# A change to a kernel

A Trainium2 kernel in raw Bass. Each change is traced through the code before it is run; then its result is given, and at the end why.

## The inputs

From the reference program:

~~~python
D_MODEL = 1024
BATCH = 1
SEQ = 512
DEPTH = 1
N_MIXERS = 2
D_FF = 4 * D_MODEL
EPS = 1e-6
GLA_HEADS = 4
GLA_DK = D_MODEL // 2
GLA_DV = D_MODEL
GLA_HEAD_K = GLA_DK // GLA_HEADS
GLA_HEAD_V = GLA_DV // GLA_HEADS
GLA_GATE_RANK = 16
GLA_GATE_NORM = 16.0
GLA_CHUNK = 64
GLA_IN = 2 * GLA_DK + 2 * GLA_DV + GLA_GATE_RANK
FOX_HEADS = 16
FOX_HEAD_DIM = D_MODEL // FOX_HEADS
FOX_BLOCK = 128
FOX_IN = 3 * D_MODEL + FOX_HEADS + D_MODEL
GDN_HEAD_K = 128
GDN_HEAD_V = 128
GDN_HEADS = D_MODEL // GDN_HEAD_V
GDN_CONV = 4
GDN_CHUNK = 64
GDN_QK_DIM = GDN_HEADS * GDN_HEAD_K
GDN_V_DIM = GDN_HEADS * GDN_HEAD_V
GDN_CONV_DIM = 2 * GDN_QK_DIM + GDN_V_DIM
ATT_HEAD_DIM = 128
ATT_HEADS = D_MODEL // ATT_HEAD_DIM
ATT_KV_HEADS = 2
ATT_Q_DIM = ATT_HEADS * ATT_HEAD_DIM
ATT_KV_DIM = ATT_KV_HEADS * ATT_HEAD_DIM
IDX_HEADS = 8
IDX_DIM = 64
TOPK_MAX = 256
Q_BLOCK = 128
ROPE_THETA = 500000.0
ROPE_FRACTION = 4
D_FF_2 = 4 * D_MODEL
_drawn_inputs = setup_inputs
def setup_inputs(seed=0):
    out = dict(first_inputs(seed))
    for name, value in second_inputs(seed + 1).items():
        if name != "x":
            out[name + "_2"] = value
    return out
def setup_inputs(seed=0):
    import zlib
    import numpy as np
    out = dict(_drawn_inputs(seed))
    spreads = {}
    factors = {'norm_mix_g_2': 3.689,
     'gdn_norm_g_2': 7.784,
     'q_norm_g_2': 8.0,
     'k_norm_g_2': 8.0,
     'norm_mlp_g_2': 11.252}
    for name, (base, spread) in spreads.items():
        noise = np.random.default_rng([zlib.crc32(name.encode()), seed]).standard_normal(out[name].shape)
        drawn = base * np.exp(spread * noise) if base else spread * noise
        out[name] = __import__('jax').numpy.asarray(drawn.astype(out[name].dtype))
    for name, factor in factors.items():
        out[name] = (out[name] * factor).astype(out[name].dtype)
    return out
~~~

## The kernel

This version passes the check below. Parts that the changes do not touch are left out, as marked.

~~~python
from contextlib import ExitStack
import numpy as np
import concourse.bass as bass
from concourse import mybir
F32 = mybir.dt.float32
F32R = mybir.dt.float32r
U32 = mybir.dt.uint32
ALU = mybir.AluOpType
ACT = mybir.ActivationFunctionType
AX = mybir.AxisListType
P = 128
SEQ, D, DFF = 512, 1024, 4096
KT = D // P
TT = SEQ // P
# ... lines 15 to 22 left out
GDN_H = 8
# ... lines 24 to 26 left out
AQ0 = GB0 + GDN_H
AK0 = AQ0 + D
AV0 = AK0 + 256
IQ0 = AV0 + 256
# ... lines 31 to 33 left out
GTB0 = GTA0 + D
CONV = 4
ATT_H, ATT_KV = 8, 2
# ... lines 37 to 40 left out
BIG = 1.0e30
G_MIX0, G_FFN0, G_FINAL, G_MIX1, G_MLP1 = 0, 8, 16, 24, 32
G_BGK, G_ON, G_GDN, G_QN, G_KN = 40, 44, 46, 47, 48
N_GAIN = 49
def host_constants():
# ... lines 46 to 53 left out
    ident = np.eye(P, dtype=np.float32)
# ... lines 55 to 68 left out
    ca, sa, pa = rope(SEQ, 32, P)
# ... lines 70 to 75 left out
def build(nc, t, out, const_square, const_wide, upto=99):
    with ExitStack() as ctx:
# ... lines 78 to 89 left out
        raw = [sb(f"raw{b}", [P, KT, P]) for b in range(2)]
        w_hi = [sb(f"w_hi{b}", [P, KT, P], F32R) for b in range(2)]
        w_lo = [sb(f"w_lo{b}", [P, KT, P], F32R) for b in range(2)]
        h_hi, h_lo = sb("h_hi", [P, KT, SEQ], F32R), sb("h_lo", [P, KT, SEQ], F32R)
        m_hi, m_lo = sb("m_hi", [P, KT, SEQ], F32R), sb("m_lo", [P, KT, SEQ], F32R)
        x = sb("x", [P, KT, SEQ])
        ident = sb("ident", [P, P])
        masks = sb("masks", [P, LEVELS + 2, P])
        swap_a, swap_i = sb("swap_a", [P, P]), sb("swap_i", [P, P])
# ... lines 99 to 101 left out
        eps = sb("eps", [P, 1])
        arena = sb("arena", [P, 22400])
        at = [0]
        def take(*shape):
            n = int(np.prod(shape))
            v = arena[:, at[0]:at[0] + n]
            at[0] += n
            assert at[0] <= 22400, at[0]
            if len(shape) == 2:
                v = v.rearrange("p (a b) -> p a b", a=shape[0])
            if len(shape) == 3:
                v = v.rearrange("p (a b c) -> p a b c", a=shape[0], b=shape[1])
            return v
        bank = [ctx.enter_context(nc.psum_tensor(f"bank{i}", [P, SEQ], F32)) for i in range(8)]
        g_bank, b = bank[0:2], bank[2:8]
# ... lines 117 to 120 left out
        sems("piece_in w_hi_ready w_ready phase_done x_in params_in consts_in out_done")
        raw_in = [sem(f"raw_in{i}") for i in range(2)]
        mm_done = [sem(f"mm_done{i}") for i in range(2)]
        bank_free = [sem(f"bank_free{i}") for i in range(2)]
        pieces_sent = [0]
        class Panel:
            def __init__(self, base, per, h, u):
                self.par = (base + u) % 2
                self.n = base + u + per * h
                self.k = (base + u - self.par) // 2 + (per // 2) * h
                self.key = (base, per, h, u)
            def next(self):
                base, per, h, u = self.key
                return Panel(base, per, h, u + 1)
        def load(sp, q, pieces):
            sp.wait_ge(s["w_ready"], q.n + 1)
            for i, (src, c) in enumerate(pieces):
                if i == len(pieces) - 1:
                    if i:
                        sp.wait_ge(s["piece_in"], 16 * pieces_sent[0])
                    sp.dma_start(raw[q.par][:, :, c:c + src.shape[2]], src).then_inc(raw_in[q.par], 16)
                else:
                    sp.dma_start(raw[q.par][:, :, c:c + src.shape[2]], src).then_inc(s["piece_in"], 16)
                    pieces_sent[0] += 1
        def act_split(act, q):
            act.wait_ge(raw_in[q.par], 16 * (q.k + 1))
            act.wait_ge(mm_done[q.par], q.k + 1)
            act.copy(w_hi[q.par][:], raw[q.par][:]).then_inc(s["w_hi_ready"], 1)
        def dve_split(dve, q):
# ... lines 150 to 155 stand in the diff
            for k in range(KT):
                if ready is not None:
                    pe.wait_ge(ready, count + k + 1)
                pe.matmul(g_bank[q.par][:], w_hi[q.par][:, k], hi[:, k], start=(k == 0), stop=False)
                pe.matmul(g_bank[q.par][:], w_hi[q.par][:, k], lo[:, k], start=False, stop=False)
                last = pe.matmul(g_bank[q.par][:], w_lo[q.par][:, k], hi[:, k], start=False, stop=(k == KT - 1))
            last.then_inc(mm_done[q.par], 1)
        def wait_panel(eng, q):
            eng.wait_ge(mm_done[q.par], q.k + 2)
        N_GK = 0
        N_GLA = 1
        N_WO0 = N_GLA + 6 * GLA_H
# ... lines 168 to 175 stand in the diff
        def rows(w):
            return w.rearrange("(k p) c -> p k c", p=P)
        def fence(eng, p):
            eng.drain().then_inc(s["phase_done"], 1)
            eng.wait_ge(s["phase_done"], 4 * p)
        at[0] = 0
        x_tok = take(TT, D)
        par_rows = take(2, P)
        sems("x_t x_s memsets par_t par_s")
        def sp_start(sp):
            gain_rows = [("l0_norm_mix", G_MIX0, 8), ("l0_norm_ffn", G_FFN0, 8), ("final_norm", G_FINAL, 8),
                         ("norm_mix_g_2", G_MIX1, 8), ("norm_mlp_g_2", G_MLP1, 8), ("l0_b_gk", G_BGK, 4),
                         ("l0_g_onorm", G_ON, 2), ("gdn_norm_g_2", G_GDN, 1), ("q_norm_g_2", G_QN, 1),
# ... lines 189 to 191 left out
            sp.dma_start(ident[:], const_square[:, 0:P]).then_inc(s["x_in"], 16)
            load(sp, Panel(N_GK, 0, 0, 0), [(rows(t["l0_w_in"])[:, :, GLA_G0:GLA_G0 + 16], 0),
# ... lines 194 to 203 left out
            sp.dma_start(swap_a[:], const_square[:, c0 + 8 * P:c0 + 9 * P]).then_inc(s["consts_in"], 16)
            sp.dma_start(swap_i[:], const_square[:, c0 + 9 * P:c0 + 10 * P]).then_inc(s["consts_in"], 16)
        PARAM_DMAS = 11
        def pe_start(pe):
            pe.sem_inc(mm_done[0], 1)
            pe.sem_inc(mm_done[1], 1)
            pe.wait_ge(s["x_in"], 32)
            for k in range(KT):
                if k >= 2:
                    pe.wait_ge(s["x_s"], k - 1)
                for tt in range(TT):
                    last = pe.transpose(b[k % 2][:, tt * P:(tt + 1) * P], x_tok[:, tt, k * P:(k + 1) * P], ident[:])
                last.then_inc(s["x_t"], 1)
            pe.wait_ge(s["params_in"], 16 * PARAM_DMAS)
            pe.transpose(b[2][:, 0:N_GAIN], par_rows[0:N_GAIN, 0, :], ident[0:N_GAIN, 0:N_GAIN]).then_inc(s["par_t"], 1)
            n = CONV * 24
            pe.transpose(b[3][:, 0:n], par_rows[0:n, 1, :], ident[0:n, 0:n]).then_inc(s["par_t"], 1)
        def act_start(act):
            for k in range(KT):
                act.wait_ge(s["x_t"], k + 1)
                act.copy(x[:, k], b[k % 2][:]).then_inc(s["x_s"], 1)
            act.wait_ge(s["par_t"], 1)
            act.copy(gains[:], b[2][:, 0:N_GAIN]).then_inc(s["par_s"], 1)
            act.wait_ge(s["par_t"], 2)
            act.copy(conv_w[:], b[3][:, 0:CONV * 24]).then_inc(s["par_s"], 1)
        def dve_start(dve):
            dve.sem_inc(s["w_ready"], 2)
            dve.sem_inc(bank_free[0], 1)
            dve.sem_inc(bank_free[1], 1)
            dve.memset(ones[:], 1.0).then_inc(s["memsets"], 1)
            dve.memset(eps[:], EPS).then_inc(s["memsets"], 1)
# ... lines 235 to 247 left out
        def act_norm(act, nm, bufs):
            sq, acc, r, hb = bufs
            i = nm.i
            for k in range(KT):
                if k >= 2:
                    act.wait_ge(s["n_acc"], KT * i + k - 1)
                act.activation(sq[:, k % 2], x[:, k], ACT.Square).then_inc(s["n_sq"], 1)
            act.wait_ge(s["n_ss"], i + 1)
            act.activation(r, b[0][:], ACT.Ln, scale=1.0 / D, bias=eps[:]).then_inc(s["n_ln"], 1)
            act.wait_ge(s["n_ln"], i + 1)
            act.activation(r, r, ACT.Exp, scale=-0.5).then_inc(s["n_r"], 1)
            if nm.split:
                for k in range(KT):
                    act.wait_ge(s["n_h"], KT * i + k + 1)
                    act.copy(h_hi[:, k], hb[:, k % 2]).then_inc(s["n_hi"], 1)
        def dve_norm(dve, nm, bufs):
            sq, acc, r, hb = bufs
            i = nm.i
            for k in range(KT):
# ... lines 267 to 269 left out
                else:
                    dve.wait_ge(s["n_acc"], KT * i + k)
                    dve.tensor_tensor(acc, acc, sq[:, k % 2], ALU.add).then_inc(s["n_acc"], 1)
# ... lines 273 to 287 left out
        def dve_norm_lo(dve, nm, hb, k):
            dve.wait_ge(s["n_hi"], KT * nm.j + k + 1)
            dve.tensor_tensor(h_lo[:, k], hb[:, k % 2], h_hi[:, k].bitcast(F32), ALU.subtract).then_inc(s["h_ready"], 1)
# ... lines 291 to 321 left out
        gla_sems = sems("q_in k_in v_in vt_ps vt_sb tg gate_r arg_r ab_r ex_r mlev_r slev at_r eb_r qe_r kd_r kdt_ps kdt_sb "
# ... lines 323 to 346 left out
        def act_gates(act):
# ... lines 348 to 350 left out
            act.copy(gk_low[0:GLA_RANK, :], g_bank[q.par][0:GLA_RANK, :]).then_inc(s["gkl"], 1)
            for h in range(GLA_H):
# ... lines 353 to 355 left out
                act.activation(gt[:, h % 2], b[h % 2][:], ACT.Abs,
                               bias=gains[:, G_BGK + h:G_BGK + h + 1]).then_inc(s["ga"], 1)
                act.wait_ge(s["ga"], h + 1)
                act.activation(gt[:, h % 2], gt[:, h % 2], ACT.Exp, scale=-1.0).then_inc(s["ge"], 1)
                act.wait_ge(s["ge"], h + 1)
                act.activation(gt[:, h % 2], gt[:, h % 2], ACT.Ln, bias=1.0).then_inc(s["gl"], 1)
        def dve_gates(dve):
# ... lines 363 to 365 left out
            dve.sem_inc(bank_free[q.par], 1)
            dve.wait_ge(s["gk_in"], 32)
            for h in range(GLA_H):
                dve.wait_ge(s["ga"], h + 1)
                dve.tensor_scalar(arg[:, h % 2], b[h % 2][:], gains[:, G_BGK + h:G_BGK + h + 1], 0.0,
                                  ALU.add, ALU.min).then_inc(s["gm"], 1)
                dve.wait_ge(s["gm"], h + 1)
                dve.wait_ge(s["gl"], h + 1)
                dve.tensor_tensor(arg[:, h % 2], arg[:, h % 2], gt[:, h % 2], ALU.subtract).then_inc(s["gd"], 1)
                dve.wait_ge(s["gd"], h + 1)
                dve.tensor_tensor_scan(b_all[:, h], keep, arg[:, h % 2], 0.0, ALU.mult, ALU.add).then_inc(s["gscan"], 1)
                dve.wait_ge(s["gscan"], h + 1)
                dve.tensor_scalar(b_all[:, h], b_all[:, h], 1.0 / GLA_GATE_NORM, None, ALU.mult).then_inc(s["gbs"], 1)
            dve.sem_inc(s["gla_done"], 1)
# ... lines 380 to 386 left out
        def pe_part(pe, q, i):
            if i == 0:
                pe.wait_ge(s["w_ready"], q.n + 3)
                pe.wait_ge(bank_free[q.par], q.k + 1)
            for k in (2 * i, 2 * i + 1):
                pe.matmul(g_bank[q.par][:], w_hi[q.par][:, k], h_hi[:, k], start=(k == 0), stop=False)
                pe.matmul(g_bank[q.par][:], w_hi[q.par][:, k], h_lo[:, k], start=False, stop=False)
                last = pe.matmul(g_bank[q.par][:], w_lo[q.par][:, k], h_hi[:, k], start=False, stop=(k == KT - 1))
            if i == 3:
                last.then_inc(mm_done[q.par], 1)
        def pe_gla(pe):
            for u in range(6):
                pe_panel(pe, Panel(N_GLA, 12, 0, u), h_hi, h_lo)
            def body(hp2, e, front):
# ... lines 401 to 406 left out
                pe.wait_ge(s["q_in"], h + 1)
# ... lines 408 to 463 left out
        def act_gla(act):
# ... lines 465 to 497 left out
            def body(hp2, e, front):
                h = 2 * hp2 + e
                yb = head_in[e][:, 2:4]
                def q(u):
                    return Panel(N_GLA, 12, hp2, 6 * (e + 1) + u)
                if front:
                    act_split(act, q(1))
                decay(h, 2)
                for xh in range(2):
                    act.wait_ge(s["vt_ps"], 2 * h + xh + 1)
                    act.copy(v_tok[:, :, xh * P:(xh + 1) * P], tiles(b[4 + xh][:])).then_inc(s["vt_sb"], 1)
                decay(h, 3)
                if front:
                    q_evac(h + 1, e + 1, 0, q(0))
                    act_split(act, q(2))
                decay(h, 4)
                decay(h, 5)
                if front:
                    q_evac(h + 1, e + 1, 1, q(1))
                    act_split(act, q(3))
                decay(h, 6)
                if front:
                    act_split(act, q(4))
                act.wait_ge(s["kdt_ps"], h + 1)
                act.copy(kd_tok, tiles(b[2][:])).then_inc(s["kdt_sb"], 1)
                if front:
                    act_split(act, q(5))
                    q_evac(h + 1, e + 1, 4, q(4))
                    act_split(act, q(6))
                for xh in range(2):
                    act.wait_ge(s["o_ps"], 2 * h + xh + 1)
                    act.activation(osq[:, xh], b[2 + xh][:], ACT.Square).then_inc(s["osq_r"], 1)
                act.wait_ge(s["on_ps"], h + 1)
                act.activation(rb, b[4][:], ACT.Ln, scale=1.0 / GLA_V, bias=eps[:]).then_inc(s["oln"], 1)
                act.wait_ge(s["oln"], h + 2)
                act.activation(rb, rb, ACT.Exp, scale=-0.5).then_inc(s["or_r"], 1)
                if front:
                    decay(h + 1, 0)
                    decay(h + 1, 1)
                    to_start(h + 1)
                    q_evac(h + 1, e + 1, 5, q(5))
                for xh in range(2):
                    act.wait_ge(s["y2"], 2 * h + xh + 1)
                    act.copy(m_hi[:, bass.ds(2 * h + xh, 1)].rearrange("p a t -> p (a t)"), yb[:, xh]).then_inc(s["y_hi"], 1)
            gla_heads(act, body)
        def dve_gla(dve):
            def evac(g, e, u, q):
                dst = head_in[e % 2][:, u]
                if u < 4:
                    wait_panel(dve, q)
                    dve.tensor_copy(dst, g_bank[q.par][:]).then_inc(s["v_in"], 1)
                    dve.wait_ge(s["v_in"], 2 * g + u - 1)
                    dve.sem_inc(bank_free[q.par], 1)
                else:
                    dve.wait_ge(s["tg"], 2 * g + u - 3)
                    dve.scalar_tensor_tensor(dst, dst, 1.0, g_bank[q.par][:], ALU.add, ALU.mult).then_inc(bank_free[q.par], 1)
            def exponent(g, i):
# ... lines 555 to 559 left out
                dve.tensor_tensor(arg[:, i % 2].rearrange("p (c t) -> p c t", t=w), v,
                                  v[:, :, c:c + 1].broadcast_to([P, SEQ // w, w]), ALU.subtract).then_inc(s["arg_r"], 1)
# ... lines 562 to 569 left out
            def body(hp2, e, front):
# ... lines 571 to 593 left out
                for c in range(NCH - 1):
# ... lines 595 to 599 left out
                    else:
                        dve.wait_ge(s["st_r"], (NCH - 1) * h + c)
                        e1 = CHUNK * (c + 1) - 1
                        dve.scalar_tensor_tensor(state[:, c + 1], state[:, c], eb[:, e1:e1 + 1], u,
                                                 ALU.mult, ALU.add).then_inc(s["st_r"], 1)
# ... lines 605 to 608 left out
                dve.tensor_tensor(osq[:, 0], osq[:, 0], osq[:, 1], ALU.add).then_inc(s["osum"], 1)
# ... lines 610 to 627 left out
            dve.sem_inc(s["y1"], 2)
            gla_heads(dve, body)
        def pool_gla(pool):
            with pool.Fori(0, GLA_H // 2) as hp2:
                for e in range(2):
                    h = 2 * hp2 + e
                    qf, kf = head_in[e][:, 0], head_in[e][:, 1]
                    def add(lv):
                        pool.wait_ge(s["sm_r"], LEVELS * h + lv + 1)
                        pool.wait_ge(s["at_r"], NL * h + lv + 1)
                        pool.tensor_tensor(a_t, a_t, tiles(sm[:, lv % 2]), ALU.add).then_inc(s["at_r"], 1)
                    pool.wait_ge(s["q_in"], h + 1)
# ... lines 640 to 672 left out
        def dve_wout(dve, base):
            with dve.Fori(0, KT // 2) as m:
                for u in range(2):
# ... lines 676 to 679 left out
                    dve.tensor_tensor(xm, xm, g_bank[q.par][:], ALU.add).then_inc(bank_free[q.par], 1)
# ... lines 681 to 695 left out
        def act_mlp(act, base, i, bufs, ends):
            rl, sq = bufs
            n = KT * GROUPS * i
            def group(g, no_next):
                for u in range(16):
# ... lines 701 to 703 left out
                    if u < 8:
                        wait_panel(act, q)
                        act.wait_ge(s["hid_ready"], n + KT * g + u + 1)
                        act.activation(rl[:, u % 2], g_bank[q.par][:], ACT.Relu).then_inc(s["rl"], 1)
# ... lines 708 to 710 left out
                        act.copy(m_hi[:, u], sq[:, u % 2]).then_inc(s["hid_hi"], 1)
# ... lines 712 to 715 left out
        def dve_mlp(dve, base, i, bufs, ends):
            rl, sq = bufs
            n = KT * GROUPS * i
            def group(g, no_next):
                for u in range(16):
# ... lines 721 to 723 left out
                    if u < 8:
                        dve.wait_ge(s["rl"], n + KT * g + u + 1)
                        dve.tensor_tensor(sq[:, u % 2], rl[:, u % 2], rl[:, u % 2], ALU.mult).then_inc(s["sqr"], 1)
                        dve.sem_inc(bank_free[q.par], 1)
                        dve.wait_ge(s["sqr"], n + KT * g + u + 1)
                        dve.wait_ge(s["hid_hi"], n + KT * g + u + 1)
                        dve.tensor_tensor(m_lo[:, u], sq[:, u % 2], m_hi[:, u].bitcast(F32),
                                          ALU.subtract).then_inc(s["hid_ready"], 1)
                    else:
                        wait_panel(dve, q)
                        dve.tensor_tensor(x[:, u - 8], x[:, u - 8], g_bank[q.par][:], ALU.add).then_inc(bank_free[q.par], 1)
                dve.sem_inc(s["down_done"], 1)
            with dve.Fori(0, GROUPS - ends) as g:
# ... lines 737 to 741 left out
        def pe_out(pe, y_tok):
            for tt in range(TT):
                for hf in range(2):
# ... lines 745 to 747 left out
                    for k in range(4):
                        last = pe.transpose(b[i % 2][:, k * P:(k + 1) * P], x[:, 4 * hf + k, tt * P:(tt + 1) * P], ident[:])
                    last.then_inc(s["y_ps"], 1)
        def act_out(act, y_tok):
            for i in range(2 * TT):
                act.wait_ge(s["y_ps"], i + 1)
                act.copy(y_tok[:, i // 2, (i % 2) * 512:(i % 2 + 1) * 512], b[i % 2][:]).then_inc(s["y_sb"], 1)
# ... lines 755 to 760 left out
        at[0] = 22400 - (SEQ + TT * 40 + ATT_H * SEQ)
        kept0 = at[0]
        gb = take(SEQ)
        gb_tok = take(TT, 40)
        o_att = take(ATT_H, SEQ)
        at[0] = 0
        ca, sa, ci, si = take(SEQ), take(SEQ), take(SEQ), take(SEQ)
        keep2 = take(SEQ)
        ak = take(2, SEQ)
        v_key = [take(TT, P) for _ in range(ATT_KV)]
        sel = take(1280)
# ... lines 772 to 785 stand in the diff
        n_max, r_sum = take(TT), take(TT)
        hp = take(4)
        small = take(SEQ)
        ik = take(SEQ)
        sc = take(1152)
        av = take(2, SEQ)
        gtmp = take(3, SEQ)
        lg = gtmp[:, 0:2]
        top8 = take(3, 8)
        assert at[0] <= kept0, (at[0], kept0)
        off = [0, 128, 384, 768]
        koff = [0, 512, 896, 1152]
        sems("t_in in1 z_ga z_ge z_gl z_gt z_mx z_sp z_g z_gb z_ea z_b wt_ps wt_sb gbt_ps gbt_sb "
             "r_sq r_ss r_ln r_r r_y rp_ps rp_cc rp_ss rp_out av_ps av_sb lg_ps lg_r lg_a sc_m mx8 rp8 sel_r zsel "
             "aq_in gtb_in s_ps ms_r nm_r nms ex_a rs_r pn_r pt_ps pt_sb pv_ps att_done")
        def sp_in1(sp):
            w = rows(t["w_in_2"][0])
# ... lines 803 to 809 stand in the diff
                    sp.wait_ge(s["phase_done"], 16)
                    for j, dst in enumerate((ca, sa, ci, si, keep2)):
                        sp.dma_start(dst, const_wide[j]).then_inc(s["t_in"], 16)
                    for j, n in enumerate(("dt_bias_2", "a_log_2")):
                        sp.dma_start(hp[0:GDN_H, j:j + 1], t[n].rearrange("a d -> d a")).then_inc(s["t_in"], 16)
        def pe_rms(pe, c, bk):
            pe.wait_ge(s["r_sq"], c + 1)
            pe.matmul(bk[:], ones[:], sq128, start=True, stop=True).then_inc(s["r_ss"], 1)
        def act_rms(act, c, src, bk):
            if isinstance(c, int) and c == 0:
                pass
            else:
                act.wait_ge(s["r_ss"], c)
                act.wait_ge(s["r_y"], c)
            act.activation(sq128, src, ACT.Square).then_inc(s["r_sq"], 1)
            act.wait_ge(s["r_ss"], c + 1)
            act.activation(r128, bk[:], ACT.Ln, scale=1.0 / P, bias=eps[:]).then_inc(s["r_ln"], 1)
            act.wait_ge(s["r_ln"], c + 1)
            act.activation(r128, r128, ACT.Exp, scale=-0.5).then_inc(s["r_r"], 1)
        def dve_rms(dve, c, src, gain):
            dve.wait_ge(s["r_r"], c + 1)
            dve.scalar_tensor_tensor(src, src, gains[:, gain:gain + 1], r128, ALU.mult, ALU.mult).then_inc(s["r_y"], 1)
        def pe_rope(pe, c, src, swap):
            if not (isinstance(c, int) and c == 0):
                pe.wait_ge(s["rp_ss"], c)
            pe.matmul(b[5][:], swap[:], src, start=True, stop=True).then_inc(s["rp_ps"], 1)
        def pool_rope(pool, c, src, cos):
            if not (isinstance(c, int) and c == 0):
                pool.wait_ge(s["rp_out"], c)
            pool.tensor_tensor(rp_c, src, cos, ALU.mult).then_inc(s["rp_cc"], 1)
        def dve_rope(dve, c, src, sin):
            if not (isinstance(c, int) and c == 0):
                dve.wait_ge(s["rp_out"], c)
            dve.wait_ge(s["rp_ps"], c + 1)
            dve.tensor_tensor(rp_s, b[5][:], sin, ALU.mult).then_inc(s["rp_ss"], 1)
            dve.wait_ge(s["rp_cc"], c + 1)
            dve.wait_ge(s["rp_ss"], c + 1)
            dve.tensor_tensor(src, rp_c, rp_s, ALU.add).then_inc(s["rp_out"], 1)
        idx_ropes = [(0, ik)] + [(1 + j, iqs[:, j]) for j in range(4)]
        def pe_in1(pe):
            for u in range(10):
                pe_panel(pe, Panel(N_IN1, 0, 0, u), h_hi, h_lo, s["h_ready"] if u == 0 else None, 2 * KT)
                if u == 1:
                    pe.wait_ge(s["in1"], 1)
                    for tt in range(TT):
                        last = pe.transpose(b[0][:, tt * P:(tt + 1) * P], small[:, tt * P:(tt + 1) * P], ident[:])
# ... lines 856 to 858 left out
            for tt in range(TT):
                last = pe.transpose(b[1][:, tt * 40:(tt + 1) * 40], gb[0:40, tt * P:(tt + 1) * P], ident[0:40, 0:40])
# ... lines 861 to 864 left out
            for c, src in idx_ropes:
                pe_rope(pe, c, src, swap_i)
            for i in range(2):
                pe_rms(pe, i, b[4])
            for i in range(2):
                pe.wait_ge(s["r_y"], i + 1)
                pe_rope(pe, 5 + i, ak[:, i], swap_a)
            for i in range(2):
                pe.wait_ge(s["in1"], 9 + i)
                for tt in range(TT):
                    last = pe.transpose(b[2 + i][:, tt * P:(tt + 1) * P], av[:, i, tt * P:(tt + 1) * P], ident[:])
                last.then_inc(s["av_ps"], 1)
            pe.wait_ge(s["wt_sb"], 1)
            pe.wait_ge(s["rp_out"], 5)
            i = 0
            for q in range(1, TT):
                for hh in range(IDX_H):
                    if i >= 2:
                        pe.wait_ge(s["lg_r"], i - 1)
                    else:
                        pe.wait_ge(s["gbt_sb"], 1)
# ... lines 886 to 892 stand in the diff
                q = Panel(N_IN1, 0, 0, u)
                act_split(act, q.next())
                wait_panel(act, q)
                act.copy(dst[u], g_bank[q.par][:]).then_inc(s["in1"], 1)
                act.wait_ge(s["in1"], u + 1)
                act.sem_inc(bank_free[q.par], 1)
                if u == 1:
                    act.wait_ge(s["wt_ps"], 1)
                    act.mul(w_tok, tiles(b[0][:])[:, :, 64:64 + IDX_H], (IDX_H * IDX_D) ** -0.5).then_inc(s["wt_sb"], 1)
                    act.wait_ge(s["t_in"], 16 * 7)
                    g = gtmp[0:GDN_H, 0]
                    act.activation(g, small[0:GDN_H, :], ACT.Abs, bias=hp[0:GDN_H, 0:1]).then_inc(s["z_ga"], 1)
                    act.activation(hp[0:GDN_H, 2:3], hp[0:GDN_H, 1:2], ACT.Exp).then_inc(s["z_ea"], 1)
                    act.wait_ge(s["z_ga"], 1)
                    act.activation(g, g, ACT.Exp, scale=-1.0).then_inc(s["z_ge"], 1)
                    act.wait_ge(s["z_ge"], 1)
                    act.activation(g, g, ACT.Ln, bias=1.0).then_inc(s["z_gl"], 1)
                    act.wait_ge(s["z_b"], 1)
                    act.activation(gb[32:32 + GDN_H, :], small[32:32 + GDN_H, :], ACT.Tanh, scale=0.5).then_inc(s["z_gt"], 1)
            act.wait_ge(s["gbt_ps"], 1)
            act.copy(gb_tok, b[1][:, 0:TT * 40].rearrange("p (t c) -> p t c", t=TT)).then_inc(s["gbt_sb"], 1)
            for i in range(2):
                act_rms(act, i, ak[:, i], b[4])
# ... lines 916 to 921 stand in the diff
                dve_split(dve, Panel(N_IN1, 0, 0, u).next())
                if u == 1:
                    g, m = gtmp[0:GDN_H, 0], gtmp[0:GDN_H, 1]
                    dve.wait_ge(s["in1"], 1)
                    dve.wait_ge(s["t_in"], 16 * 7)
                    dve.tensor_scalar(m, small[0:GDN_H, :], hp[0:GDN_H, 0:1], 0.0, ALU.add, ALU.max).then_inc(s["z_mx"], 1)
                    dve.wait_ge(s["z_mx"], 1)
                    dve.wait_ge(s["z_gl"], 1)
                    dve.tensor_tensor(m, m, g, ALU.add).then_inc(s["z_sp"], 1)
# ... lines 931 to 935 left out
                    dve.tensor_tensor_scan(gb[0:GDN_H, :], keep2[0:GDN_H, :], m, 0.0, ALU.mult, ALU.add).then_inc(s["z_gb"], 1)
                    dve.wait_ge(s["z_gt"], 1)
                    bt = gb[32:32 + GDN_H, :]
                    dve.tensor_scalar(bt, bt, 1.0, 0.5, ALU.add, ALU.mult).then_inc(s["z_gb"], 1)
                    dve.sem_inc(s["z_b"], 1)
            for c, src in idx_ropes:
                dve_rope(dve, c, src, si)
            for i in range(2):
                dve_rms(dve, i, ak[:, i], G_KN)
            for i in range(2):
                dve_rope(dve, 5 + i, ak[:, i], sa)
# ... lines 947 to 949 left out
            for q in range(1, TT):
                n = P * (q + 1)
                acc = sc[:, sco[q]:sco[q] + n]
                for hh in range(IDX_H):
                    dve.wait_ge(s["lg_ps"], i + 1)
                    w = w_tok[:, q, hh:hh + 1]
                    if hh == 0:
# ... lines 957 to 960 left out
                        dve.sem_inc(s["lg_a"], 1)
                    else:
# ... lines 963 to 966 left out
                        dve.tensor_tensor(acc, acc, lgt, ALU.add).then_inc(s["lg_a"], 1)
                    i += 1
            dve.wait_ge(s["sc_m"], 3)
            with dve.Fori(0, TOPK // 8):
# ... lines 971 to 977 left out
            for q in range(1, TT):
                n = P * (q + 1)
                dve.tensor_scalar(sel[:, off[q]:off[q] + n], sc[:, sco[q]:sco[q] + n], TAKEN, 1.0,
                                  ALU.is_equal, ALU.subtract).then_inc(s["sel_r"], 1)
            dve.wait_ge(s["sel_r"], 3)
            dve.wait_ge(s["zsel"], 2)
        def pool_in1(pool):
            pool.wait_ge(s["t_in"], 16 * 7)
            pool.wait_ge(s["in1"], 6)
            for c, src in idx_ropes:
                pool_rope(pool, c, src, ci)
            for i in range(2):
                pool.wait_ge(s["r_y"], i + 1)
                pool_rope(pool, 5 + i, ak[:, i], ca)
            pool.memset(sel[:, 0:P], 0.0).then_inc(s["zsel"], 1)
            pool.wait_ge(s["zsel"], 1)
            pool.affine_select(out=sel[:, 0:P], in_=sel[:, 0:P], compare_op=ALU.is_ge, fill=-1.0, base=0,
# ... lines 995 to 1095 stand in the diff
        tz = take(2, SEQ)
        zg = take(2, SEQ)
        kbe, q_dec = take(SEQ), take(SEQ)
        pick = take(2, P)
        gc_b, be_b, eg_b = take(SEQ), take(SEQ), take(SEQ)
        sq2 = take(2, SEQ)
        kb = take(SEQ)
        dec = take(TT, P)
        ek = take(SEQ)
        a_tr = take(TT, P)
# ... lines 1106 to 1125 left out
        def sp_gdn(sp):
            w = rows(t["w_in_2"][0])
            with sp.Fori(0, GDN_H // 2) as hp2:
                for e in range(2):
                    for u, c in enumerate((QKV0, QKV0 + 1024, QKV0 + 2048, Z0, GTA0)):
                        load(sp, Panel(N_GDN, 10, hp2, 5 * e + u), [(w[:, :, bass.ds(c + P * e + 2 * P * hp2, P)], 0)])
        def gdn_heads(eng, body):
            with eng.Fori(0, GDN_H // 2 - 1) as hp2:
                body(hp2, 0, True)
                body(hp2, 1, True)
            body(GDN_H // 2 - 1, 0, True)
# ... lines 1137 to 1143 left out
        def pe_gdn(pe):
# ... lines 1145 to 1151 left out
            def body(hp2, e, front):
# ... lines 1153 to 1264 left out
        def act_conv_in(act, g, q, u):
            wait_panel(act, q)
            act.wait_ge(s["ub0"], 3 * g + u + 1)
            act.copy(ub[:, CONV - 1:CONV - 1 + SEQ], g_bank[q.par][:]).then_inc(s["c_in"], 1)
            act.wait_ge(s["c_in"], 3 * g + u + 1)
            act.sem_inc(bank_free[q.par], 1)
        def act_tanh(act, i, par, src):
            if not (isinstance(i, int) and i < 2):
                act.wait_ge(s["tz_d"], i - 1)
            act.activation(tz[:, par], src, ACT.Tanh, scale=0.5).then_inc(s["tz_t"], 1)
        def act_l2(act, g, banks):
            for i in range(2):
                act.wait_ge(s["l_ss"], 2 * g + i + 1)
                act.activation(rr[:, i], banks[i][:], ACT.Ln, scale=0.25, bias=eps[:]).then_inc(s["l_ln"], 1)
            for i in range(2):
                act.wait_ge(s["l_ln"], 2 * g + i + 1)
                act.activation(rr[:, i], rr[:, i], ACT.Exp, scale=-0.5).then_inc(s["l_r"], 1)
        def act_bcast(act, g, i, bk):
            act.wait_ge(s["bc_ps"], 2 * g + i + 1)
            act.copy(gc_b if i == 0 else be_b, bk[:]).then_inc(s["bc_sb"], 1)
        def act_gdn(act):
# ... lines 1286 to 1297 left out
            for i in range(2):
                act.wait_ge(s["c_s"], i + 1)
                act.activation(sq2[:, i], qkv[:, i], ACT.Square).then_inc(s["l_sq"], 1)
# ... lines 1301 to 1303 left out
            act.activation(ek, ek, ACT.Exp, scale=-1.0).then_inc(s["ek_b"], 1)
            act.sem_inc(s["oo_ln"], 1)
            def body(hp2, e, front):
# ... lines 1307 to 1313 left out
                def tok(i):
                    act.wait_ge(s["tok_ps"], 3 * h + i + 1)
                    act.copy((vb_tok, kbe_tok, kdec_tok)[i], tiles(b[(4, 5, 4)[i]][:])).then_inc(s["tok_sb"], 1)
# ... lines 1317 to 1343 left out
                for f in range(2):
                    act.copy(u_m[:, 2 * f:2 * f + 2], tiles(b[2 * f + 1][:])[:, 2 * f:2 * f + 2]).then_inc(s["u_sb"], 1)
                act.copy(w_t, b[4][:]).then_inc(s["u_sb"], 1)
                if front:
                    act_split(act, q(3))
                    act.wait_ge(s["c_s"], 3 * g + 1)
                    act.activation(sq2[:, 0], qkv[:, o], ACT.Square).then_inc(s["l_sq"], 1)
# ... lines 1351 to 1353 left out
                    act.activation(sq2[:, 1], qkv[:, o + 1], ACT.Square).then_inc(s["l_sq"], 1)
# ... lines 1355 to 1365 left out
                act.activation(o_sq, y_m.rearrange("p t c -> p (t c)"), ACT.Square).then_inc(s["oo_sq"], 1)
                if front:
                    act.wait_ge(s["ek_a"], g + 1)
                    act.activation(ek, ek, ACT.Exp, scale=-1.0).then_inc(s["ek_b"], 1)
# ... lines 1370 to 1383 left out
        def dve_gdn(dve):
# ... lines 1385 to 1467 left out
            def body(hp2, e, front):
# ... lines 1469 to 1690 left out
            dve.sem_inc(s["att_done"], 1)
# ... lines 1692 to 1730 left out
~~~

## The check

Each version is built for the chip and then run in the instruction-level simulator with its race detector on. The run must end, and the outputs must be finite and agree with the reference within bounds. A version can fail by a data race, a semaphore race, a deadlock, NaN or inf, wrong values, a read of memory that it has not written, or a refusal by the build. The simulator fills memory that was never written with NaN and refuses most reads of bytes that still belong to an earlier tile.

## Change 1, to the kernel above

~~~diff
--- before.py
+++ after.py
@@ -150,6 +150,10 @@
             dve.wait_ge(s["w_hi_ready"], q.n + 1)
             dve.tensor_tensor(w_lo[q.par][:], raw[q.par][:], w_hi[q.par][:].bitcast(F32),
                               ALU.subtract).then_inc(s["w_ready"], 1)
+        def pool_split(pool, q):
+            pool.wait_ge(s["w_hi_ready"], q.n + 1)
+            pool.tensor_tensor(w_lo[q.par][:], raw[q.par][:], w_hi[q.par][:].bitcast(F32),
+                               ALU.subtract).then_inc(s["w_ready"], 1)
         def pe_panel(pe, q, hi, lo, ready=None, count=0):
             pe.wait_ge(s["w_ready"], q.n + 3)
             pe.wait_ge(bank_free[q.par], q.k + 1)
@@ -168,8 +172,8 @@
         N_FF0 = N_WO0 + KT
         GROUPS = DFF // D
         N_IN1 = N_FF0 + 16 * GROUPS
-        N_ATT = N_IN1 + 10
-        N_GDN = N_ATT + 2 * ATT_H
+        N_ATT = N_IN1 + 10 + ATT_H
+        N_GDN = N_ATT + ATT_H
         N_WO1 = N_GDN + 5 * GDN_H
         N_FF1 = N_WO1 + KT
         N_END = N_FF1 + 16 * GROUPS
@@ -772,14 +776,13 @@
         r0 = at[0]
         ms = take(1280)
         p_t = take(1280)
-        aq = take(SEQ)
+        aq = take(2, SEQ)
         r1, at[0] = at[0], r0
         iqs = take(4, SEQ)
         at[0] = r0
         nb2 = norm_bufs()
         assert at[0] <= r1
         at[0] = r1
-        gtb = take(SEQ)
         rp_c, rp_s = take(SEQ), take(SEQ)
         r128, sq128 = take(SEQ), take(SEQ)
         w_tok = take(TT, IDX_H)
@@ -803,7 +806,7 @@
             first = Panel(N_IN1, 0, 0, 0)
             load(sp, first, [(w[:, :, c:c + 32], d) for c, d in ((GA0, 0), (GB0, 32), (IW0, 64), (GTA0, 96))])
             load(sp, Panel(N_IN1, 0, 0, 1), [(w[:, :, IK0:IK0 + IDX_D], 0), (w[:, :, IK0:IK0 + IDX_D], IDX_D)])
-            cols = [IQ0 + P * i for i in range(4)] + [AK0, AK0 + P, AV0, AV0 + P]
+            cols = [IQ0 + P * i for i in range(4)] + [AK0, AK0 + P, AV0, AV0 + P] + [GTB0 + P * i for i in range(ATT_H)]
             for i, c in enumerate(cols):
                 load(sp, Panel(N_IN1, 0, 0, 2 + i), [(w[:, :, c:c + P], 0)])
                 if i == 0:
@@ -886,7 +889,10 @@
                     r = slice(IDX_D * (hh % 2), IDX_D * (hh % 2) + IDX_D)
                     pe.matmul(b[i % 2][:, 0:P * (q + 1)], iqs[r, hh // 2, q * P:(q + 1) * P], ik[r, 0:P * (q + 1)],
                               start=True, stop=True).then_inc(s["lg_ps"], 1)
+                    pe_part(pe, Panel(N_IN1, 0, 0, 10 + i // 4), i % 4)
                     i += 1
+            for u in range(10 + i // 4, 10 + ATT_H):
+                pe_panel(pe, Panel(N_IN1, 0, 0, u), h_hi, h_lo)
         def act_in1(act):
             dst = [small, ik] + [iqs[:, j] for j in range(4)] + [ak[:, 0], ak[:, 1], av[:, 0], av[:, 1]]
             for u in range(10):
@@ -916,6 +922,13 @@
             for i in range(2):
                 act.wait_ge(s["av_ps"], i + 1)
                 act.copy(v_key[i], tiles(b[2 + i][:])).then_inc(s["av_sb"], 1)
+            for h in range(ATT_H):
+                q = Panel(N_IN1, 0, 0, 10 + h)
+                act_split(act, q.next())
+                wait_panel(act, q)
+                act.activation(o_att[:, h], g_bank[q.par][:], ACT.Tanh, scale=0.5).then_inc(s["gtb_in"], 1)
+                act.wait_ge(s["gtb_in"], h + 1)
+                act.sem_inc(bank_free[q.par], 1)
         def dve_in1(dve):
             dve.memset(gb[0:64, :], 0.0).then_inc(s["z_b"], 1)
             for u in range(10):
@@ -995,101 +1008,128 @@
                                pattern=[[-1, P]], channel_multiplier=1).then_inc(s["zsel"], 1)
             sco = [None, 0, 256, 640]
             for q in range(1, TT):
+                for u in range(3 * q + 8, min(3 * q + 11, 18)):
+                    pool_split(pool, Panel(N_IN1, 0, 0, u))
                 pool.wait_ge(s["lg_a"], IDX_H * q)
                 d = sc[:, sco[q] + P * q:sco[q] + P * (q + 1)]
                 pool.affine_select(out=d, in_=d, compare_op=ALU.is_ge, fill=NOT_CAUSAL, base=0,
                                    pattern=[[-1, P]], channel_multiplier=1).then_inc(s["sc_m"], 1)
+            pool_split(pool, Panel(N_IN1, 0, 0, 18))
         HPK = ATT_H // ATT_KV
+        def att_heads(eng, body):
+            with eng.Fori(0, HPK // 2) as pair:
+                body(pair, 0, 0, True)
+                body(pair, 1, 0, True)
+            for pair in range(HPK // 2, ATT_H // 2):
+                body(pair, 0, 1, True)
+                body(pair, 1, 1, pair < ATT_H // 2 - 1)
         def sp_att(sp):
             w = rows(t["w_in_2"][0])
-            for kv in range(ATT_KV):
-                with sp.Fori(0, HPK) as j:
-                    for u, c in enumerate((AQ0, GTB0)):
-                        load(sp, Panel(N_ATT + 2 * HPK * kv, 2, j, u), [(w[:, :, bass.ds(c + HPK * kv * P + P * j, P)], 0)])
+            with sp.Fori(0, ATT_H // 2) as pair:
+                for e in range(2):
+                    load(sp, Panel(N_ATT, 2, pair, e), [(w[:, :, bass.ds(AQ0 + P * e + 2 * P * pair, P)], 0)])
         def pe_att(pe):
-            for kv in range(ATT_KV):
-                with pe.Fori(0, HPK) as j:
-                    h = j + HPK * kv
-                    for u in range(2):
-                        pe_panel(pe, Panel(N_ATT + 2 * HPK * kv, 2, j, u), h_hi, h_lo)
-                    pe.wait_ge(s["att_done"], h + 1)
-                    pe_rms(pe, h + 2, b[4])
-                    pe.wait_ge(s["r_y"], h + 3)
-                    pe_rope(pe, h + 7, aq, swap_a)
-                    pe.wait_ge(s["rp_out"], h + 8)
-                    for q in range(TT):
-                        pe.matmul(b[q][:, 0:P * (q + 1)], aq[:, q * P:(q + 1) * P], ak[:, kv, 0:P * (q + 1)],
-                                  start=True, stop=True).then_inc(s["s_ps"], 1)
-                    pe.wait_ge(s["pn_r"], TT * h + TT)
-                    for k in range(TT):
-                        for q in range(k, TT):
-                            last = pe.transpose(b[k][:, (q - k) * P:(q - k + 1) * P],
-                                                ms[:, off[q] + k * P:off[q] + (k + 1) * P], ident[:])
-                        last.then_inc(s["pt_ps"], 1)
-                    for k in range(TT):
-                        pe.wait_ge(s["pt_sb"], TT * h + k + 1)
-                        last = pe.matmul(b[4][:, k * P:SEQ], v_key[kv][:, k, :], p_t[:, koff[k]:koff[k] + SEQ - k * P],
-                                         start=(k == 0), stop=(k == TT - 1), skip_group_check=True)
-                    last.then_inc(s["pv_ps"], 1)
+            pe_panel(pe, Panel(N_ATT, 2, 0, 0), h_hi, h_lo)
+            pe_rms(pe, 2, b[5])
+            pe.wait_ge(s["r_y"], 3)
+            pe_rope(pe, 7, aq[:, 0], swap_a)
+            def body(pair, e, kv, front):
+                h = 2 * pair + e
+                pe.wait_ge(s["rp_out"], h + 8)
+                for q in range(TT):
+                    pe.matmul(b[q][:, 0:P * (q + 1)], aq[:, e, q * P:(q + 1) * P], ak[:, kv, 0:P * (q + 1)],
+                              start=True, stop=True).then_inc(s["s_ps"], 1)
+                if front:
+                    for i in range(4):
+                        pe_part(pe, Panel(N_ATT, 2, pair, e + 1), i)
+                    pe_rms(pe, h + 3, b[5])
+                pe.wait_ge(s["pn_r"], TT * h + TT)
+                for k in range(TT):
+                    for q in range(k, TT):
+                        last = pe.transpose(b[k][:, (q - k) * P:(q - k + 1) * P],
+                                            ms[:, off[q] + k * P:off[q] + (k + 1) * P], ident[:])
+                    last.then_inc(s["pt_ps"], 1)
+                if front:
+                    pe.wait_ge(s["r_y"], h + 4)
+                    pe_rope(pe, h + 8, aq[:, 1 - e], swap_a)
+                pe.wait_ge(s["att_done"], h + 1)
+                for k in range(TT):
+                    pe.wait_ge(s["pt_sb"], TT * h + k + 1)
+                    last = pe.matmul(b[4][:, k * P:SEQ], v_key[kv][:, k, :], p_t[:, koff[k]:koff[k] + SEQ - k * P],
+                                     start=(k == 0), stop=(k == TT - 1), skip_group_check=True)
+                last.then_inc(s["pv_ps"], 1)
+            att_heads(pe, body)
         def act_att(act):
-            for kv in range(ATT_KV):
-                with act.Fori(0, HPK) as j:
-                    h = j + HPK * kv
-                    for u in range(2):
-                        q = Panel(N_ATT + 2 * HPK * kv, 2, j, u)
-                        act_split(act, q.next())
-                        wait_panel(act, q)
-                        if u == 0:
-                            act.wait_ge(s["att_done"], h + 1)
-                            act.copy(aq, g_bank[q.par][:]).then_inc(s["aq_in"], 1)
-                            act.wait_ge(s["aq_in"], h + 1)
-                        else:
-                            act.activation(gtb, g_bank[q.par][:], ACT.Tanh, scale=0.5).then_inc(s["gtb_in"], 1)
-                            act.wait_ge(s["gtb_in"], h + 1)
-                        act.sem_inc(bank_free[q.par], 1)
-                    act_rms(act, h + 2, aq, b[4])
-                    for q in range(TT):
-                        act.wait_ge(s["nms"], h + 1)
-                        m = ms[:, off[q]:off[q] + P * (q + 1)]
-                        act.activation(m, m, ACT.Exp, scale=P ** -0.5, bias=n_max[:, q:q + 1],
-                                       accum_out=r_sum[:, q:q + 1]).then_inc(s["ex_a"], 1)
-                    for k in range(TT):
-                        act.wait_ge(s["pt_ps"], TT * h + k + 1)
-                        act.copy(p_t[:, koff[k]:koff[k] + SEQ - k * P], b[k][:, 0:SEQ - k * P]).then_inc(s["pt_sb"], 1)
+            def q_in(g, par, q):
+                act_split(act, q.next())
+                wait_panel(act, q)
+                act.copy(aq[:, par], g_bank[q.par][:]).then_inc(s["aq_in"], 1)
+                act.wait_ge(s["aq_in"], g + 1)
+                act.sem_inc(bank_free[q.par], 1)
+                act.wait_ge(s["r_ss"], g + 2)
+                act.activation(sq128, aq[:, par], ACT.Square).then_inc(s["r_sq"], 1)
+            def rsqrt(g):
+                act.wait_ge(s["r_ss"], g + 3)
+                act.wait_ge(s["r_y"], g + 2)
+                act.activation(r128, b[5][:], ACT.Ln, scale=1.0 / P, bias=eps[:]).then_inc(s["r_ln"], 1)
+                act.wait_ge(s["r_ln"], g + 3)
+                act.activation(r128, r128, ACT.Exp, scale=-0.5).then_inc(s["r_r"], 1)
+            q_in(0, 0, Panel(N_ATT, 2, 0, 0))
+            rsqrt(0)
+            def body(pair, e, kv, front):
+                h = 2 * pair + e
+                if front:
+                    q_in(h + 1, 1 - e, Panel(N_ATT, 2, pair, e + 1))
+                for q in range(TT):
+                    act.wait_ge(s["nms"], h + 1)
+                    m = ms[:, off[q]:off[q] + P * (q + 1)]
+                    act.activation(m, m, ACT.Exp, scale=P ** -0.5, bias=n_max[:, q:q + 1],
+                                   accum_out=r_sum[:, q:q + 1]).then_inc(s["ex_a"], 1)
+                if front:
+                    rsqrt(h + 1)
+                for k in range(TT):
+                    act.wait_ge(s["pt_ps"], TT * h + k + 1)
+                    act.copy(p_t[:, koff[k]:koff[k] + SEQ - k * P], b[k][:, 0:SEQ - k * P]).then_inc(s["pt_sb"], 1)
+            att_heads(act, body)
         def dve_att(dve):
-            for kv in range(ATT_KV):
-                with dve.Fori(0, HPK) as j:
-                    h = j + HPK * kv
-                    for u in range(2):
-                        dve_split(dve, Panel(N_ATT + 2 * HPK * kv, 2, j, u).next())
-                    dve_rms(dve, h + 2, aq, G_QN)
-                    dve_rope(dve, h + 7, aq, sa)
-                    for q in range(TT):
-                        dve.wait_ge(s["s_ps"], TT * h + q + 1)
-                        n = P * (q + 1)
-                        m = ms[:, off[q]:off[q] + n]
-                        dve.scalar_tensor_tensor(m, sel[:, off[q]:off[q] + n], BIG, b[q][:, 0:n],
-                                                 ALU.mult, ALU.add).then_inc(s["ms_r"], 1)
-                    for q in range(TT):
-                        dve.wait_ge(s["ms_r"], TT * h + q + 1)
-                        dve.tensor_reduce(n_max[:, q:q + 1], ms[:, off[q]:off[q] + P * (q + 1)], AX.X, ALU.max,
-                                          negate=True).then_inc(s["nm_r"], 1)
-                    dve.wait_ge(s["nm_r"], TT * h + TT)
-                    dve.tensor_scalar(n_max, n_max, P ** -0.5, None, ALU.mult).then_inc(s["nms"], 1)
-                    dve.wait_ge(s["ex_a"], TT * h + TT)
-                    dve.reciprocal(r_sum, r_sum).then_inc(s["rs_r"], 1)
-                    dve.wait_ge(s["rs_r"], h + 1)
-                    for q in range(TT):
-                        m = ms[:, off[q]:off[q] + P * (q + 1)]
-                        dve.tensor_scalar(m, m, r_sum[:, q:q + 1], None, ALU.mult).then_inc(s["pn_r"], 1)
-                    dve.wait_ge(s["pv_ps"], h + 1)
-                    dve.wait_ge(s["gtb_in"], h + 1)
-                    dve.scalar_tensor_tensor(o_att[:, bass.ds(h, 1)].rearrange("p a t -> p (a t)"), gtb, 1.0, b[4][:],
-                                             ALU.add, ALU.mult).then_inc(s["att_done"], 1)
+            dve_split(dve, Panel(N_ATT, 2, 0, 0).next())
+            dve_rms(dve, 2, aq[:, 0], G_QN)
+            dve_rope(dve, 7, aq[:, 0], sa)
+            def body(pair, e, kv, front):
+                h = 2 * pair + e
+                for q in range(TT):
+                    dve.wait_ge(s["s_ps"], TT * h + q + 1)
+                    n = P * (q + 1)
+                    m = ms[:, off[q]:off[q] + n]
+                    dve.scalar_tensor_tensor(m, sel[:, off[q]:off[q] + n], BIG, b[q][:, 0:n],
+                                             ALU.mult, ALU.add).then_inc(s["ms_r"], 1)
+                for q in range(TT):
+                    dve.wait_ge(s["ms_r"], TT * h + q + 1)
+                    dve.tensor_reduce(n_max[:, q:q + 1], ms[:, off[q]:off[q] + P * (q + 1)], AX.X, ALU.max,
+                                      negate=True).then_inc(s["nm_r"], 1)
+                dve.wait_ge(s["nm_r"], TT * h + TT)
+                dve.tensor_scalar(n_max, n_max, P ** -0.5, None, ALU.mult).then_inc(s["nms"], 1)
+                if front:
+                    dve_split(dve, Panel(N_ATT, 2, pair, e + 1).next())
+                dve.wait_ge(s["ex_a"], TT * h + TT)
+                dve.reciprocal(r_sum, r_sum).then_inc(s["rs_r"], 1)
+                dve.wait_ge(s["rs_r"], h + 1)
+                for q in range(TT):
+                    m = ms[:, off[q]:off[q] + P * (q + 1)]
+                    dve.tensor_scalar(m, m, r_sum[:, q:q + 1], None, ALU.mult).then_inc(s["pn_r"], 1)
+                if front:
+                    dve_rms(dve, h + 3, aq[:, 1 - e], G_QN)
+                    dve_rope(dve, h + 8, aq[:, 1 - e], sa)
+                dve.wait_ge(s["pv_ps"], h + 1)
+                o = o_att[:, bass.ds(h, 1)].rearrange("p a t -> p (a t)")
+                dve.scalar_tensor_tensor(o, o, 1.0, b[4][:], ALU.add, ALU.mult).then_inc(s["att_done"], 1)
+            att_heads(dve, body)
         def pool_att(pool):
-            with pool.Fori(0, ATT_H) as h:
-                pool.wait_ge(s["r_y"], h + 3)
-                pool_rope(pool, h + 7, aq, ca)
+            with pool.Fori(0, ATT_H // 2) as pair:
+                for e in range(2):
+                    h = 2 * pair + e
+                    pool.wait_ge(s["r_y"], h + 3)
+                    pool_rope(pool, h + 7, aq[:, e], ca)
         at[0] = 0
         ub = take(SEQ + CONV)
         qkv = take(2 * 3, SEQ)
~~~

### Trace

1. The diff, hunk by hunk.
 - `pool_split` is new: Pool writes `w_lo`, reads `raw` and `w_hi`, and increments `w_ready`.
 - `N_ATT` moves to `N_IN1 + 18` and the phase has 8 panels.
 - `aq` becomes `take(2, SEQ)` and `gtb` goes.
 - `sp_in1` loads 8 gate panels, u = 10..17.
 - `pe_in1` runs those panels, partly through `pe_part` inside the index-logit loop.
 - `act_in1` splits 11..18 and writes tanh to `o_att`.
 - `pool_in1` splits 11..18.
 - The attention functions are pipelined by one head: `att_heads`, banks `b[0:6]`, `aq[:, e]`, and semaphores `r_*`, `rp_*`, `att_done`, `pt_*`.

2. Panel numbering. N_GLA = 1, N_WO0 = 25, N_FF0 = 33, N_IN1 = 97, so N_ATT = 115 and N_GDN = 123. The old value was 97 + 10 + 16 = 123, so later panels keep their numbers. `Panel(N_ATT, 2, pair, e)` has n = 115 + e + 2·pair, and k grows by 1 per pair with parity fixed. This closes.

3. Space. `aq` gains 512 floats and lies before `r1`; `gtb` loses 512 after it. The net is zero, and `assert at[0] <= r1` gets looser. `iqs` covers r0..r0+2048 and `aq` starts at r0+2560, so they do not overlap.

4. Who splits each panel? Numbers are relative to N_IN1. ACT in `act_in1` makes `w_hi` for 1..10, then 11..18. `q_in(0, ...)` makes 19. DVE in `dve_in1` splits 1..10. For Pool, `range(3*q+8, min(3*q+11, 18))` gives 11,12,13, then 14,15,16, then 17, and the final call gives 18. DVE's first split in `dve_att` is `Panel(N_ATT,2,0,0).next()`, which is 19. Each panel is split once, so the count is right: split n normally takes `w_ready` to N_IN1 + n + 3.

5. Pool operand legality: `raw`, `w_hi` and `w_lo` are all SBUF, and no PSUM operand goes to Pool. This closes.

6. Can the in1 pipeline deadlock? PE at i = 4..7 runs panel 11 and needs Pool split 11, which Pool issues before `wait_ge(s["lg_a"], 8)`. Split 13 needs ACT split 13, which needs `mm_done` of panel 11, ending at i = 7. Split 16 needs panel 14, done at i = 19. Split 17 needs panel 15, done at i = 23. Split 18 needs panel 16, run after the loop. The printed DVE waits on `sc_m` only after all logits. ACT frees a bank after each tanh. The lines that increment `lg_r` are left out; the last printed ACT work in this phase does not touch it. No cycle appears.

7. `w_ready` now has two incrementing engines. First handover, DVE 10 to Pool 11: can 11 land before 10? `pool_in1` runs its ropes first, and `pool_rope` for c ≥ 1 waits `rp_out`, which DVE increments in `dve_rope`, after split 10 on its queue. VectorE is strict FIFO in the Trainium skill's PSUM page. `dve_rope` also waits on its own earlier results. ACT reaches split 11 only after `act_rms` has waited `r_y`, also later DVE work. Pool 11 follows DVE 10, so this handover closes.

8. Second handover, Pool 18 to DVE 19. Does anything make DVE 19 wait for Pool 18?
 - DVE's wait is `dve.wait_ge(s["w_hi_ready"], q.n + 1)`, satisfied by ACT split 19.
 - ACT split 19 waits `raw_in` of 19 and `mm_done` of panel 17.
 - The load of 19 is `sp.wait_ge(s["w_ready"], q.n + 1)`, that is N_IN1 + 20, reached by splits through 17.
 - Panel 17's matmul waits `q.n + 3` = N_IN1 + 20, again splits through 17.
 - DVE's earlier waits are `sc_m` ≥ 3 and `zsel` ≥ 2. Pool's third `affine_select` increments `sc_m` before the line `pool_split(pool, Panel(N_IN1, 0, 0, 18))`.
 - Pool 18 itself waits only for ACT's `w_hi` of 18.
 None of these orders Pool 18 before DVE 19.

9. Consequence with numbers, relative to N_IN1. After split 17, `w_ready` = 20. Pool 18 and DVE 19 each add 1, from separate engines. PE in `pe_att` runs `pe_panel(pe, Panel(N_ATT, 2, 0, 0), h_hi, h_lo)`, which waits `w_ready` ≥ 21. Either increment can meet it. If DVE's is first, PE reads `w_lo[0]` while Pool may still be writing panel 18's low part. The load of panel 20 into `raw[0]` also waits for 21, and `raw[0]` is what Pool 18 reads. So the value 21 no longer names one event.

10. Could a phase fence between in1 and attention order it? The dispatch lines are left out. `fence` exists, but the printed code points the other way: in1 and attention share one arena layout, the `r_*` and `rp_*` counts run on across them, and `dve_in1` ends by waiting `zsel` and `sel_r` by hand, which a drain-and-fence would make needless. The printed lines hold no fence there.

11. On the likely schedule DVE does 32 top-k trips after `sc_m`, if `TOPK` is 256, so Pool 18 likely lands first and values come out right. That is timing, not order.

12. Attention body, remaining places.
 - `aq[:, 1-e]` is overwritten for h+1 after ACT saw `pt_ps` of h-1, which PE issues after the scores that read it.
 - `b[5]` serves both rms and rope. `pe_rms(h+3)` follows PE's wait `rp_out` ≥ h+8, which covers DVE's read. `pe_rope(h+8)` follows `r_y` ≥ h+4, after ACT's Ln read.
 - `sq128` is rewritten after `r_ss` ≥ g+2, and `r128` after `r_y` ≥ g+2.
 - `b[4]` is rewritten after `att_done` ≥ h+1.
 - `b[0:4]` for the next head follow PE's waits on `pt_sb`.
 These close.

13. The removed `gtb_in` wait in DVE: tanh into `o_att[:, h]` is confirmed by ACT's own `act.wait_ge(s["gtb_in"], h + 1)` before any later `r_r`, and DVE has passed `r_r` in `dve_rms` before it reads `o`. This closes. Last trip: h = 6 splits `Panel(N_ATT,2,3,1).next()`, which is N_GDN, and h = 7 splits nothing. That count is right.

14. Weighing: no space, legality, deadlock or value fault was found. The one open fault is step 8's handover, where `w_ready` is incremented by Pool 18 and DVE 19 with no order between them while PE and SP wait for 21. The simulated values would probably be right, but the detector should refuse the ambiguous wait. The forecast is a semaphore race, tempered by the unseen dispatch lines.

Verdict before the run: it fails with a semaphore race (chance of passing: 24 in 100).

### Result

The version failed with a semaphore race.

~~~text
SemaphoreRace: DVE (I-8461) increments semaphore 102:w_ready from 118 to 119 and is not ordered after SP (I-10652)'s wait for it >= 118, which can be met by Pool (I-10477) (incremented it to 118) and also by this update: on hardware the wait may pass after either.
~~~

## Trying a fix

Steps 8 and 9 found it: `w_ready` reaches 118 by Pool's split of panel 115 and 119 by DVE's of 116, while SP's wait for 118 loads panel 117. DVE needs an order after Pool's increment; its first attention split is the only open handover.

~~~diff
--- before.py
+++ after.py
@@ -1093,4 +1093,5 @@
             att_heads(act, body)
         def dve_att(dve):
+            dve.wait_ge(s["w_ready"], N_ATT + 3)
             dve_split(dve, Panel(N_ATT, 2, 0, 0).next())
             dve_rms(dve, 2, aq[:, 0], G_QN)
~~~

`N_ATT + 3` is 118, and DVE's own next increment follows the wait, so only Pool's last split can complete that count. The increment to 119 then comes after those counted by SP and PE. Pool's last split needs the low parts through panel 113 and ACT's high part, none from DVE's attention code, so no cycle appears. The count of increments is unchanged. The remaining risk is a second fault in the pipelined attention or in left-out dispatch lines. Chance of passing: 85 in 100.

The patched version passed the check.

The run confirms that one DVE wait cures the printed race, with no second fault; the patched version was not run on a chip. It gives up overlap of DVE's split of panel 116 with Pool's of 115, and holds the DVE work queued behind it too. The passing run fits step 7: the handover from DVE's panel 107 to Pool's 108 needs no added wait. "The only open handover" holds for the printed lines.

## Why change 1 failed

Where each increment adds 1, as these splits do, a wait for a count names one event only if each other increment of that semaphore is ordered after the wait, or after the increments that the wait counted. Before the change DVE made each of these splits, and its strict FIFO kept the counts in panel order. The wait for Pool's last increment supplies that order across engines.

A chip could be harmed: were DVE first, SP could overwrite `raw[1]` while Pool reads it, and PE could read an unfinished `w_lo[1]`. No printed run showed bad values.

The trace in hindsight. The forecast was right. Step 8 decided it: "None of these orders Pool 18 before DVE 19", and step 9 drew the count and named the SP load of panel 20 relative to N_IN1.

Step 9 is false in its buffers: "PE reads `w_lo[0]`" and "the load of panel 20 into `raw[0]`". Relative panels 18 and 20 are absolute 115 and 117, both odd, so both buffers have index 1.

Step 10 rested on left-out dispatch lines; the result settles that no fence orders the pair. Step 11 took "32 top-k trips" from a `TOPK` whose definition is not printed; it is 128, which makes 16 trips. Step 7's first handover stands: the patched version passes without a wait there.

To carry over. When increments of one counting semaphore move from one engine to another, check at each handover, for every wait that counts the old engine's increments, that the new engine's first increment is ordered after that wait or after the increments that it counts; waits on the data feeding the new increment may reach back only to an earlier count.
